# A change to a kernel

A Trainium2 kernel in raw Bass. Each change is traced through the code before it is run; then its result is given, and at the end why.

## The inputs

From the reference program:

~~~python
D_MODEL = 1024
BATCH = 1
SEQ = 512
DEPTH = 2
N_MIXERS = 2
POOL_WINDOWS = (2, 4, 8, 16)
N_POOL_GROUPS = len(POOL_WINDOWS)
POOL_GROUP_DIM = D_MODEL // N_POOL_GROUPS
HEAD_DIM = 64
N_HEADS = D_MODEL // HEAD_DIM
DIL_CONFIGS = ((128, 1), (512, 4), (2048, 16))
N_DIL_GROUPS = len(DIL_CONFIGS)
ATTN_WIDTH = N_HEADS * HEAD_DIM
QKV_WIDTH = N_DIL_GROUPS * 3 * ATTN_WIDTH
D_FF = 2816
MACARON_WEIGHT = 0.5
ALPHA = (2.0 * DEPTH) ** 0.25
BETA = (8.0 * DEPTH) ** -0.25
LN_EPS = 1e-5
MASK_VALUE = -1e30
N_A = DEPTH // 2
N_B = DEPTH - N_A
N_META = 16
A_EXPAND = 128
A_HEADS = D_MODEL // A_EXPAND
A_DV = D_MODEL // A_HEADS
A_CHUNK = 64
B_HEADS = 16
B_HDIM = D_MODEL // B_HEADS
Q_BLOCK = 128
FG_BIAS_INIT = 2.0
D_FF_2 = ((8 * D_MODEL // 3 + 63) // 64) * 64
CONV_W = 3
EPS = 1e-6
_drawn_inputs = setup_inputs
def setup_inputs(seed=0):
    out = dict(first_inputs(seed))
    for name, value in second_inputs(seed + 1).items():
        if name != "x":
            out[name + "_2"] = value
    return out
def setup_inputs(seed=0):
    import zlib
    import numpy as np
    out = dict(_drawn_inputs(seed))
    spreads = {}
    factors = {}
    for name, (base, spread) in spreads.items():
        noise = np.random.default_rng([zlib.crc32(name.encode()), seed]).standard_normal(out[name].shape)
        drawn = base * np.exp(spread * noise) if base else spread * noise
        out[name] = jnp.asarray(drawn.astype(out[name].dtype))
    for name, factor in factors.items():
        out[name] = (out[name] * factor).astype(out[name].dtype)
    return out
~~~

## The kernel

This version passes the check below. Parts that the changes do not touch are left out, as marked.

~~~python
from contextlib import ExitStack
import numpy as np
import concourse.bass as bass
from concourse import mybir
F32 = mybir.dt.float32
F32R = mybir.dt.float32r
ACT = mybir.ActivationFunctionType
ALU = mybir.AluOpType
AX_X = mybir.AxisListType.X
P = 128
D = 1024
KD = D // P
S = 512
# ... lines 14 to 16 left out
KF = FF // P
FF2 = 2752
RING = 4
AHEAD = 2
ALPHA = 4.0 ** 0.25
LN_EPS = 1e-5
# ... lines 23 to 29 stand in the diff
HD = 64
DIL = ((64, 1), (64, 4), (64, 16))
R4 = 4
NI = S // R4
MASKED = -1e30
CH = 64
# ... lines 36 to 39 left out
def param_columns():
    out = {}
    at = 0
    sizes = [(f"ln_{what}{l}{j}", KD) for l in range(2) for j in range(3) for what in ("gain", "bias")]
# ... lines 44 to 51 left out
PARAM, N_PARAM = param_columns()
# ... lines 53 to 57 left out
N_BIAS = 4 * WIN
# ... lines 59 to 89 left out
def plan():
    stages = []
    at = dict(
        u0=0,
# ... lines 94 to 97 left out
        x0=0,
        n0=0,
        g0=0,
        q0=0,
        p0=0,
        c0=0,
        j0=0,
        w0=0,
# ... lines 106 to 111 stand in the diff
    def add(kind, counts={}, **more):
        lead = stages[-1].get("lead", 0) if stages else 0
        held = [st["halved"] for st in stages if "halved" in st][-1:] or [0]
        stages.append(dict(kind=kind, led=max(0, lead - AHEAD), held=held[0], **at, **more))
        for key, n in counts.items():
            at[key + "0"] += n
    def down(kind, units, chunks, lead, **more):
        halved = LATE[len(chunks)]
        sums = dict(q=1 + 2 * (KD + halved), p=KD + halved) if kind == "project" else \
            dict(j=1 + KD + halved, w=KD + halved)
        add(kind, dict(u=units, t=KD, z=halved, e=halved * len(chunks), **sums, **more.pop("counts")),
# ... lines 123 to 129 stand in the diff
    def project2(units, chunks, lead, after, *outs):
        down("project2", units, chunks, lead, counts=dict(v=1, a=2 * KD, **inputs(*outs)), after=after, outs=outs)
    def ffn2(l, lead, after, *outs):
        add("glu2", dict(u=2 * KF, t=2 * KF, c=KF, h=KF), l=l)
        project2(3 * KD, K_CHUNKS, lead, after, *outs)
    def ffn1(l, j, lead):
        add("glu", dict(u=2 * KF, t=2 * KF, g=KF, h=KF))
        project("h", 0, K_CHUNKS, 0.5, l, j, lead)
    add("load", dict(x=2 * KD), lead=4)
    ffn1(0, 0, lead=4)
    add("pool_in", dict(u=KD, t=KD, h=KD))
    add("pool_group", dict(u=2, t=KD, h=KD))
    project("h", KD, (KD,), 1.0, 0, 1, lead=4)
    ffn1(0, 2, lead=4)
    ffn1(1, 0, lead=4)
    add("attend1", dict(u=9 * KD, t=9 * KD, x=KD))
    project("x", 0, (KD,), 1.0, 1, 1, lead=4)
    ffn1(1, 2, lead=2)
# ... lines 148 to 158 left out
STAGES, UNITS = plan()
def weight_stream(w):
# ... lines 161 to 164 left out
    at = 0
# ... lines 166 to 206 left out
    def ffn2(l):
        both, down = w["ffn_w_up_2"][l], w["ffn_w_down_2"][l]
# ... lines 209 to 226 left out
def build(nc, wstream, xT, metaT, params, consts, out):
    with ExitStack() as ctx:
        top = [0]
        def at(name, shape, dt=F32, offset=None):
            size = -(-int(np.prod(shape[1:])) * 4 // 64) * 64
            if offset is None:
                offset = top[0]
                top[0] += size
            assert base + offset + size <= nc.sbuf_usable_end, (name, offset, size)
            return nc.alloc_sbuf_tensor_at(name, shape, dt, offset=base + offset)
        def sem(name):
            return ctx.enter_context(nc.semaphore(name))
# ... lines 239 to 242 left out
        res = at("res", [P, KD, T])
        x_hi = at("x_hi", [P, KD, T], F32R)
        x_lo_at = top[0]
        x_lo = at("x_lo", [P, KD, T], F32R)
        par = at("par", [P, N_PARAM])
        ident = at("ident", [P, P])
        mean_w = at("mean_w", [P, P])
# ... lines 250 to 256 stand in the diff
        pair = at("pair", [P, 2, T])
        upad2 = at("upad2", [P, 2, T + 2])
        hidden0 = top[0]
        h_hi = at("h_hi", [P, KF, T], F32R)
        h_lo = at("h_lo", [P, KF, T], F32R)
        top[0] = hidden0 + 2 * KD * T * 4
# ... lines 263 to 276 left out
        bias = at("bias", [P, N_BIAS])
# ... lines 278 to 317 left out
        f_probT = at("f_probT", [P, 2, 5, P], offset=mixer0)
        f_prob = pair
        ps = ctx.enter_context(nc.psum_tensor("ps", [P, 8, 512], F32))
        s_load = [sem(f"s_load{i}") for i in range(RING)]
        s_init = sem("s_init")
        s_x = [[sem(f"s_x{h}{k}") for k in range(KD // 2)] for h in range(2)]
        s_tab = sem("s_tab")
        s_hi = sem("s_hi")
        s_lo = sem("s_lo")
        s_unit = sem("s_unit")
        s_evac = sem("s_evac")
        s_silu = sem("s_silu")
        s_hhi = sem("s_hhi")
        s_hlo = sem("s_hlo")
        s_sq = sem("s_sq")
        s_sum = sem("s_sum")
        s_za = sem("s_za")
# ... lines 335 to 345 stand in the diff
        s_eps = sem("s_eps")
        s_pad = sem("s_pad")
        s_win = sem("s_win")
        A = {name: sem("s_a_" + name) for name in (
            "vtr", "val", "score", "add", "top", "wide", "far", "top_all", "scoreT", "addT", "x",
            "exp", "pv", "rec", "att")}
# ... lines 352 to 385 left out
        def half_cols(tok, h):
            c0, n = half_of(tok, h)
            return slice(c0, c0 + n)
        def half_bank(slot, tok, h):
            return ps[:, 2 * slot + h, 0:half_of(tok, h)[1]]
        def beside(st, k, tile=None, split=None):
            two = (3, 6) if st["kind"] == "project2" else (2, 5)
            tiles, units = ({-1: (0, 1), two[0]: (2,), two[1]: (3,)},) * 2 \
                if len(st["chunks"]) == 1 else ({4: (0,)}, {0: (1,), 3: (2,), 5: (3,)})
            for q in tiles.get(k, ()) if tile else ():
                tile(q)
            for j in units.get(k, ()) if split else ():
                if j < st["lead"]:
                    u = st["u0"] + len(st["chunks"]) * KD + j
                    split(u, u % RING)
        def own_units(st):
            n = len(st["chunks"])
            return range(st["u0"] + n * (KD - st["halved"]) + AHEAD,
# ... lines 404 to 411 stand in the diff
            return ap.rearrange("p (i r) -> p i r", r=R4)
        def past(eng, s, n):
            if not (isinstance(n, int) and n < 1):
                eng.wait_ge(s, n)
        def window(b):
            return max(P * b - HD, 0), min(P * b + P + HD, S)
# ... lines 418 to 426 left out
        def chunk_width(c):
            return sum(n for _, n, _ in chunk_parts(c))
# ... lines 429 to 448 left out
        def _(sp):
# ... lines 450 to 459 left out
            for dst, src in ((par[:, :], params), (ident[:, :], consts[:, C_ID:C_ID + P]),
# ... lines 461 to 463 left out
                sp.dma_start(dst, src).then_inc(s_init, 16)
# ... lines 465 to 473 left out
            for h in range(2):
                c0, n = half_of(T, h)
                skip = META if h == 0 else 0
                for k in range(0, KD, 2):
                    sp.wait_ge(s_add, STAGES[-1]["a0"] - 2 * KD + KD * h + k + 2)
                    sp.dma_start(out.rearrange("(k p) t -> p k t", p=P)[:, k:k + 2, c0 + skip - META:c0 + n - META],
                                 res[:, k:k + 2, c0 + skip:c0 + n]).then_inc(s_out, 16)
            sp.wait_ge(s_out, KD * 16)
        @block.tensor
        def _(pe):
# ... lines 484 to 491 left out
            def unit(u, slot, tile_slot, tok, src, k0, kn, first=True, last=True, ready=None, between=None):
                pe.wait_ge(s_lo, u + 1)
                for k in range(kn):
# ... lines 495 to 499 left out
                    if k == kn - 1:
                        m.then_inc(s_unit, 1)
# ... lines 502 to 504 left out
            def first_units(st, count, tok):
# ... lines 506 to 510 left out
                x0 = st["x0"] - 2 * KD
# ... lines 512 to 516 left out
                for group, k, j in ((g, k, j) for g in groups for k in range(KD) for j in g):
                    if k == 0:
                        pe.wait_ge(s_lo, st["u0"] + j + 1)
                    if j == 0:
                        pe.wait_ge(s_xhi, x0 + k + 1)
# ... lines 522 to 525 left out
                for k in range(KD):
                    pe.wait_ge(s_xlo, x0 + k + 1)
# ... lines 528 to 531 left out
                for group, k, j in ((g, k, j) for g in groups for k in range(KD) for j in g):
                    if j == 0:
                        pe.wait_ge(s_xlo, x0 + KD + k + 1)
# ... lines 535 to 537 left out
                    if k == KD - 1:
                        m.then_inc(s_unit, 1)
# ... lines 540 to 548 left out
            def project(st):
                chunks, tok, halved = st["chunks"], T if st["kind"] == "project2" else S, st["halved"]
# ... lines 551 to 754 left out
            def hgrn(st):
# ... lines 756 to 803 left out
                def step(n, odd, before, before2):
                    start = isinstance(n, int) and n == 0
                    if start:
                        first_units(st, 2, T)
                    for j in range(2 if start else 0, 4):
                        u, t = st["u0"] + 4 * n + j, st["t0"] + 4 * n + j
                        pe.wait_ge(s_evac, t - 1)
                        unit(u, (st["u0"] + j) % RING, j % 2, T, x_src, 0, KD)
                        if j == 0 and before2:
                            mean_square(n - 2)
                        if j >= 1 and before:
                            (turn_and_score, state_steps, outputs)[j - 1](n - 1)
# ... lines 816 to 934 left out
        def _(act):
            def split(u, slot):
# ... lines 937 to 939 left out
                if not (isinstance(u, int) and u < RING):
                    act.wait_ge(s_unit, u - RING + 1)
                act.activation(w_hi[:, slot], raw[:, slot], ACT.Copy).then_inc(s_hi, 1)
# ... lines 943 to 949 left out
            def load(st):
                split(0, 0)
                for h in range(2):
                    for k in range(KD):
                        if k % 2 == 0:
                            act.wait_ge(s_x[h][k // 2], 16)
                        act.activation(x_hi[:, k, half_cols(S, h)], res[:, k, half_cols(S, h)], ACT.Copy)\
                            .then_inc(s_xhi, 1)
# ... lines 958 to 961 left out
            def glu(st):
                def body(i):
                    for f in range(2):
# ... lines 965 to 968 left out
                        act.wait_ge(s_unit, st["u0"] + 4 * i + 2 * f + 1)
# ... lines 970 to 975 left out
                        act.activation(h_hi[:, bass.ds(k, 1), META:T].rearrange("p a t -> p (a t)"),
                                       pair[:, f, META:T], ACT.Copy).then_inc(s_hhi, 1)
# ... lines 978 to 980 left out
            def project(st):
                chunks, full, m = st["chunks"], KD - st["halved"], st["halved"]
                def square(k, h, before):
                    act.wait_ge(s_sum, st["q0"] + 1 + 2 * before)
                    c = slice(META, T) if h is None else half_cols(S, h)
                    act.activation(pair[:, 0, c], res[:, k, c], ACT.Square).then_inc(s_sq, 1)
# ... lines 987 to 993 stand in the diff
                    act.activation(r, r, ACT.Ln).then_inc(s_var, 1)
                    act.wait_ge(s_var, v + 4)
                    act.activation(r, r, ACT.Exp, scale=-0.5).then_inc(s_var, 1)
# ... lines 997 to 1020 stand in the diff
                    for c in range(len(chunks)):
                        split_ahead(st, k, len(chunks), c)
                    act.wait_ge(s_evac, st["t0"] + k + 1)
                    square(k, None, k)
                for u in own_units(st):
# ... lines 1026 to 1031 left out
                for k in range(KD):
                    affine(0, k)
                    beside(st, k, late_tile, split)
                root(1)
                for k in range(KD):
                    affine(1, k)
            def pool_in(st):
                for n in range(KD):
                    split_ahead(st, 0, 1, n)
                    act.wait_ge(s_unit, st["u0"] + n + 1)
# ... lines 1042 to 1050 left out
            def high_mixed(n):
                act.wait_ge(s_win, win_steps(n + 1))
                act.activation(h_hi[:, n, META:T], pair[:, n % 2, META:T], ACT.Copy).then_inc(s_hhi, 1)
            def pool_group(st):
                for v in range(2):
                    split(st["u0"] + v + AHEAD, (st["u0"] + v + AHEAD) % RING)
                    act.wait_ge(s_unit, st["u0"] + v + 1)
                    for n in range(4 * v, 4 * v + 4):
                        act.wait_ge(s_hlo, st["h0"] + n - 1)
                        act.activation(pair[:, n % 2, META:T], psv(n % RING), ACT.Copy,
                                       scale=par_of("pool_scale", n)).then_inc(s_evac, 1)
                        act.wait_ge(s_evac, st["t0"] + n + 1)
                        act.activation(h_hi[:, KD + n, META:T], pair[:, n % 2, META:T], ACT.Copy).then_inc(s_hhi, 1)
            def attend1(st):
                def take(p, j):
                    w = 9 * p + j
                    act.wait_ge(s_unit, st["u0"] + w + 1)
# ... lines 1068 to 1079 left out
                    scale = HD ** -0.5 if j in (0, 2, 4) else 1.0
                    act.activation(dst, src, ACT.Copy, scale=scale).then_inc(s_evac, 1)
# ... lines 1082 to 1120 left out
                for k in range(KD):
                    act.wait_ge(A["att"], 2 * k + 2)
                    act.activation(x_hi[:, k, META:T], att[:, k, :], ACT.Copy).then_inc(s_xhi, 1)
            def glu2(st):
                def high(k, h):
                    act.wait_ge(s_h, h + 1)
                    act.activation(h_hi[:, bass.ds(k, 1), :].rearrange("p a t -> p (a t)"), pair[:, 1, :],
                                   ACT.Copy).then_inc(s_hhi, 1)
                def body(i):
                    for f in range(2):
# ... lines 1131 to 1134 left out
                        act.wait_ge(s_unit, st["u0"] + 4 * i + 2 * f + 1)
                        if not (isinstance(c, int) and c < 1):
                            act.wait_ge(s_cv, 6 * c - 3)
                        act.activation(sbv(upad2[:, 0, 2:], T), psv(slot, T), ACT.Copy).then_inc(s_evac, 1)
# ... lines 1139 to 1141 left out
                        act.wait_ge(s_unit, st["u0"] + 4 * i + 2 * f + 2)
                        past(act, s_cv, 6 * c)
                        act.activation(sbv(upad2[:, 1, 2:], T), psv(slot + 1, T), ACT.Copy).then_inc(s_evac, 1)
# ... lines 1145 to 1150 left out
            def project2(st):
                chunks, full, m = st["chunks"], KD - st["halved"], st["halved"]
                def take(k, h, before):
                    act.wait_ge(s_sum2, st["j0"] + 1 + before)
# ... lines 1155 to 1161 left out
                    act.activation(dst, src, ACT.Copy).then_inc(s_za if h == 0 else s_evac, 1)
                def late_tile(q):
                    act.wait_ge(s_unit, st["u0"] + len(chunks) * (full + q + 1))
                    take(full + q, 1, full + m + q)
                load_log_exp()
                for k in range(full):
                    for c in range(len(chunks)):
                        split_ahead(st, k, len(chunks), c)
                    act.wait_ge(s_unit, st["u0"] + len(chunks) * (k + 1))
# ... lines 1171 to 1173 left out
                for q in range(m):
                    act.wait_ge(s_ua, st["e0"] + len(chunks) * (q + 1))
# ... lines 1176 to 1222 left out
            def hgrn(st):
# ... lines 1224 to 1267 left out
                def step(n, odd, before, before2):
                    if before:
                        load_log_exp()
                        decays(n - 1)
                    take(n, odd, 0)
                    if before2:
                        root(n - 2)
                        high(n - 2)
                    take(n, odd, 1)
                    if before:
                        copies(n - 1)
                    take(n, odd, 2)
                    take(n, odd, 3)
                    if before:
                        squares(n - 1)
# ... lines 1283 to 1299 left out
            def fox_values(st):
                z = f_b[:, :, :]
                for n in range(1 + KD):
                    split(st["u0"] + n + AHEAD, (st["u0"] + n + AHEAD) % RING)
                    act.wait_ge(s_unit, st["u0"] + n + 1)
                    src = psv(n % 2, T)
                    if n == 0:
                        act.activation(sbv(z[:, 0, :], T), src, ACT.Identity,
                                       bias=par[:, PARAM["fg_b"]:PARAM["fg_b"] + 1]).then_inc(s_evac, 1)
# ... lines 1309 to 1311 left out
                    act.activation(h_hi[:, v, :], h_mix[:, v, :], ACT.Copy).then_inc(s_hhi, 1)
                    if v >= 2:
                        act.wait_ge(FX["vtr"], v - 1)
                    act.activation(sbv(pair[:, v % 2, :], T), src, ACT.Copy).then_inc(s_evac, 1)
                    if n == 1:
                        act.wait_ge(FX["c"], 1)
                        act.activation(z[:, 1, :], z[:, 1, :], ACT.Exp, scale=-1.0).then_inc(FX["c"], 1)
# ... lines 1319 to 1321 left out
            def fox(st):
# ... lines 1323 to 1345 left out
                def pair_step(p, q, buf, jobs):
                    for c in range(1, 2 * KD + 1):
                        if c % KD == 0:
# ... lines 1349 to 1351 left out
                            act.wait_ge(s_unit, st["u0"] + v + 1)
                            if not (isinstance(p, int) and p < 2):
                                act.wait_ge(FX["score"], NJ * (p - 1))
                            act.activation(sbv(f_qk[:, buf, j, :], T), psv(0, T), ACT.Copy,
                                           scale=HD ** -0.5 if j else 1.0).then_inc(s_evac, 1)
# ... lines 1357 to 1368 left out
                act.wait_ge(s_unit, st["u0"] + 2 * KD)
                for k in range(KD):
                    act.wait_ge(FX["oe"], 5 * (k + 1))
                    act.activation(h_hi[:, k, :], f_o[:, k, :], ACT.Copy).then_inc(s_hhi, 1)
# ... lines 1373 to 1379 left out
        def _(dve):
            def split(u, slot):
# ... lines 1382 to 1384 left out
                if not (isinstance(u, int) and u < RING):
                    dve.wait_ge(s_unit, u - RING + 1)
# ... lines 1387 to 1393 left out
            def load(st):
                dve.memset(eps[:, 0:1], EPS).then_inc(s_eps, 1)
                split(0, 0)
                for h in range(2):
                    for k in range(KD):
                        dve.wait_ge(s_xhi, KD * h + k + 1)
                        c = half_cols(S, h)
                        dve.tensor_tensor(x_lo[:, k, c], res[:, k, c], x_hi[:, k, c].bitcast(F32), ALU.subtract)\
                            .then_inc(s_xlo, 1)
# ... lines 1403 to 1406 left out
            def glu(st):
                def body(i):
                    for f in range(2):
# ... lines 1410 to 1413 left out
                        dve.wait_ge(s_unit, st["u0"] + 4 * i + 2 * f + 2)
                        dve.tensor_tensor(pair[:, f, META:T], pair[:, f, META:T], psv(slot), ALU.mult)\
# ... lines 1416 to 1419 left out
                        dve.tensor_tensor(h_lo[:, h, META:T].rearrange("p a t -> p (a t)"), pair[:, f, META:T],
                                          h_hi[:, h, META:T].rearrange("p a t -> p (a t)").bitcast(F32),
                                          ALU.subtract).then_inc(s_hlo, 1)
                body(0)
                with dve.Fori(1, KF // 2) as i:
                    body(i)
            def project(st):
                chunks, full, m = st["chunks"], KD - st["halved"], st["halved"]
# ... lines 1428 to 1434 stand in the diff
                    z = res[:, k, c]
                    dve.scalar_tensor_tensor(out=z, in0=src, scalar=st["coef"], in1=z, op0=ALU.mult, op1=ALU.add)\
                        .then_inc(taken, 1)
                    dve.wait_ge(taken, count)
                    dve.wait_ge(s_sum, cleared + 2 * before)
                    dve.tensor_tensor(sums[:, 0, c], sums[:, 0, c], z, ALU.add).then_inc(s_sum, 1)
                    dve.wait_ge(s_sq, st["p0"] + before + 1)
                    dve.tensor_tensor(sums[:, 1, c], sums[:, 1, c], pair[:, 0, c], ALU.add).then_inc(s_sum, 1)
                def late_tile(q):
                    dve.wait_ge(s_unit, st["u0"] + len(chunks) * (full + q + 1))
                    take(full + q, 1, full + m + q, s_evac, st["t0"] + full + q + 1)
                def variance(h):
                    v, r = 10 * st["n0"] + 5 * h, rstd[:, half_cols(S, h)]
                    dve.wait_ge(s_var, v + 1)
                    dve.wait_ge(s_stat, 4 * st["n0"] + 2 * h + 2)
                    dve.tensor_tensor(r, ps[:, 2 + h, 0:S // 2], pair[:, 1, half_cols(S, h)], ALU.subtract)\
# ... lines 1451 to 1486 stand in the diff
                    dve.wait_ge(s_unit, st["u0"] + len(chunks) * (k + 1))
                    take(k, None, k, s_evac, st["t0"] + k + 1)
                for u in own_units(st):
                    split(u, u % RING)
                for q in range(m):
                    dve.wait_ge(s_ua, st["e0"] + len(chunks) * (q + 1))
# ... lines 1493 to 1506 stand in the diff
                    g = n // 2
                    w, done = POOL_WINDOWS[g], win_steps(n)
                    h = w // 2
                    dve.wait_ge(s_evac, st["t0"] + n + 1)
                    src, width, step = upad[:, n % 2, PAD - h:PAD - h + S + w - 1], S + w - 1, 1
                    while step < w:
                        width = S + w - 2 * step
# ... lines 1514 to 1516 left out
                        dve.tensor_tensor(dst, src[:, 0:width], src[:, step:step + width], ALU.add).then_inc(s_win, 1)
                        src, step, done = dst, 2 * step, done + 1
                    dve.wait_ge(s_win, done)
                    dst = win[:, done % 2, 0:S]
                    dve.tensor_tensor(dst, src, invc[:, g, :], ALU.mult).then_inc(s_win, 1)
                    done += 1
                    dve.wait_ge(s_win, done)
                    dve.tensor_tensor(pair[:, n % 2, META:T], dst, upad[:, n % 2, PAD:PAD + S], ALU.subtract)\
                        .then_inc(s_win, 1)
                def low(n):
                    dve.wait_ge(s_hhi, st["h0"] + n + 1)
                    dve.tensor_tensor(h_lo[:, n, META:T], pair[:, n % 2, META:T], h_hi[:, n, META:T].bitcast(F32),
                                      ALU.subtract).then_inc(s_hlo, 1)
# ... lines 1530 to 1536 left out
            def pool_group(st):
                for v in range(2):
                    split(st["u0"] + v + AHEAD, (st["u0"] + v + AHEAD) % RING)
                    for n in range(4 * v, 4 * v + 4):
                        dve.wait_ge(s_hhi, st["h0"] + n + 1)
                        dve.tensor_tensor(h_lo[:, KD + n, META:T], pair[:, n % 2, META:T],
                                          h_hi[:, KD + n, META:T].bitcast(F32), ALU.subtract).then_inc(s_hlo, 1)
            def attend1(st):
# ... lines 1545 to 1558 left out
                def tops(p, c):
# ... lines 1560 to 1565 left out
                    for half in range(2):
                        x = biased[:, half, c % 2, :]
                        dve.scalar_tensor_tensor(out=x[:, 0:n], in0=chunk_bias(c), scalar=slope(p, half),
                                                 in1=ps[:, score_bank(c, half), 0:n], op0=ALU.mult, op1=ALU.add)\
                            .then_inc(A["add"], 1)
                    for half in range(2):
                        x = biased[:, half, c % 2, :]
                        dve.wait_ge(A["add"], 8 * p + 2 * c + half + 1)
# ... lines 1574 to 1587 left out
                def shift(p, c):
# ... lines 1589 to 1597 left out
                    for half in range(2):
# ... lines 1599 to 1602 left out
                        if c < 2:
# ... lines 1604 to 1606 left out
                            dve.tensor_tensor(x4, x4, tops_of, ALU.subtract).then_inc(A["x"], 1)
# ... lines 1608 to 1613 left out
                def normalise(p, half):
                    o, total = head(half), head(1 - half)
                    dve.wait_ge(A["pv"], 2 * p + half + 1)
                    dve.reciprocal(recip[o, :], ps[total, 6 + half, :]).then_inc(A["rec"], 1)
                    dve.wait_ge(A["rec"], 2 * p + half + 1)
                    dve.tensor_tensor(att[o, p, :].rearrange("p (i r) -> p r i", r=R4),
                                      ps[o, 6 + half, :].rearrange("p (r i) -> p r i", r=R4),
                                      recip[o, :].rearrange("p (r i) -> p r i", r=R4), ALU.mult).then_inc(A["att"], 1)
# ... lines 1622 to 1658 left out
                for k in range(KD):
                    dve.wait_ge(s_xhi, st["x0"] + k + 1)
                    dve.tensor_tensor(x_lo[:, k, META:T], att[:, k, :], x_hi[:, k, META:T].bitcast(F32),
                                      ALU.subtract).then_inc(s_xlo, 1)
            def glu2(st):
# ... lines 1664 to 1676 left out
                def low(k):
                    dve.wait_ge(s_hhi, st["h0"] + k + 1)
                    h = bass.ds(k, 1)
                    dve.tensor_tensor(h_lo[:, h, :].rearrange("p a t -> p (a t)"), pair[:, 1, :],
                                      h_hi[:, h, :].rearrange("p a t -> p (a t)").bitcast(F32),
                                      ALU.subtract).then_inc(s_hlo, 1)
# ... lines 1683 to 1705 left out
            def project2(st):
                chunks, full, m = st["chunks"], KD - st["halved"], st["halved"]
# ... lines 1708 to 1715 left out
                def normalise(h, k):
                    c = half_cols(T, h)
                    if k == 0:
                        dve.wait_ge(s_root1, 4 * st["v0"] + 2 * h + 2)
                    dve.scalar_tensor_tensor(out=mix[:, k, c], in0=mix[:, k, c], scalar=par_of(st["after"], k),
                                             in1=rstd[:, c], op0=ALU.mult, op1=ALU.mult).then_inc(s_mx, 1)
# ... lines 1722 to 1757 left out
            def hgrn(st):
# ... lines 1759 to 1813 left out
                    dve.tensor_tensor(g_atm[:, :], g_atm[:, :], g_keep[0:META, 1, 0:META], ALU.max).then_inc(G["at"], 1)
# ... lines 1815 to 1847 left out
                def step(n, odd, before, before2):
                    if before:
                        decays(n - 1)
                    split(st["u0"] + 4 * n + 0 + AHEAD, (st["u0"] + 0 + AHEAD) % RING)
                    if before2:
                        with_eps(n - 2)
                        finish(n - 2, odd)
                    split(st["u0"] + 4 * n + 1 + AHEAD, (st["u0"] + 1 + AHEAD) % RING)
                    forget(n)
                    if before:
                        clip(n - 1)
                    split(st["u0"] + 4 * n + 2 + AHEAD, (st["u0"] + 2 + AHEAD) % RING)
                    if before:
                        states(n - 1)
                    split(st["u0"] + 4 * n + 3 + AHEAD, (st["u0"] + 3 + AHEAD) % RING)
                    if before:
                        take(n - 1)
                bounds()
                dve.wait_ge(G["tab"], 32)
                dve.tensor_scalar(g_keep[:, 1, :], g_keep[:, 0, :], -1.0, None, ALU.mult).then_inc(G["neg"], 1)
# ... lines 1868 to 1883 left out
            def fox_values(st):
# ... lines 1885 to 1887 left out
                def gates(step):
                    if step == 0:
                        dve.wait_ge(s_evac, st["t0"] + 1)
                        dve.scalar_tensor_tensor(out=z[:, 1, :], in0=z[:, 0, :], scalar=-1.0, in1=z[:, 0, :],
                                                 op0=ALU.mult, op1=ALU.max).then_inc(FX["c"], 1)
                    if step == 1:
                        dve.wait_ge(FX["c"], 2)
                        dve.tensor_scalar(z[:, 1, :], z[:, 1, :], 1.0, None, ALU.add).then_inc(FX["c"], 1)
                    if step == 2:
                        dve.wait_ge(FX["c"], 4)
                        dve.scalar_tensor_tensor(out=z[:, 1, :], in0=z[:, 0, :], scalar=0.0, in1=z[:, 1, :],
                                                 op0=ALU.min, op1=ALU.subtract).then_inc(FX["c"], 1)
# ... lines 1900 to 1908 left out
                def query_input(k):
                    if k < KD:
                        dve.scalar_tensor_tensor(out=h_mix[:, k, :], in0=res[:, k, :], scalar=par_of("norm10", k),
                                                 in1=rstd[:, :], op0=ALU.mult, op1=ALU.mult).then_inc(s_y, 1)
                    if k >= 1:
                        dve.wait_ge(s_hhi, st["h0"] + k)
                        dve.tensor_tensor(h_lo[:, k - 1, :], h_mix[:, k - 1, :], h_hi[:, k - 1, :].bitcast(F32),
                                          ALU.subtract).then_inc(s_hlo, 1)
# ... lines 1917 to 1928 left out
            def fox(st):
# ... lines 1930 to 1934 left out
                def job(p, m, only_from=0):
# ... lines 1936 to 1958 left out
                    if only_from < 3 and back(p, m, 2):
# ... lines 1960 to 1963 left out
                        dve.tensor_scalar(f_otok[:, b, half * HD:(half + 1) * HD], ps[:, 7, 0:HD],
                                          stat[:, 4 + mm % 2:5 + mm % 2], None, ALU.mult).then_inc(FX["on"], 1)
# ... lines 1966 to 1993 left out
                for k in range(KD):
                    dve.wait_ge(s_hhi, st["h0"] + k + 1)
                    dve.tensor_tensor(h_lo[:, k, :], f_o[:, k, :], h_hi[:, k, :].bitcast(F32), ALU.subtract)\
                        .then_inc(s_hlo, 1)
            run = dict(load=load, glu=glu, project=project, pool_in=pool_in,
                       pool_group=pool_group, attend1=attend1, glu2=glu2, project2=project2,
                       renorm=renorm, hgrn=hgrn, fox_values=fox_values, fox=fox)
            for st in STAGES:
                if st["kind"] in run:
                    run[st["kind"]](st)
        @block.gpsimd
        def _(pool):
            def load(st):
# ... lines 2007 to 2031 stand in the diff
                    pool.memset(upad[:, :, :], 0.0).then_inc(s_pad, 1)
                    pool.dma_start(invc[:, :, :], consts[:, C_POOL:C_POOL + 4 * S].rearrange("p (g s) -> p g s", g=4))\
                        .then_inc(s_tab, 16)
                if st["kind"] == "hgrn":
                    pool.wait_ge(s_xlo, st["x0"])
                    pool.dma_start(g_chunk[:, :], consts[:, C_CHUNK:C_CHUNK + T]).then_inc(G["tab"], 16)
                    pool.dma_start(g_keep[:, 0, :], consts[:, C_KEEP:C_KEEP + S]).then_inc(G["tab"], 16)
                if st["kind"] == "fox_values":
                    pool.wait_ge(s_xlo, st["x0"])
                    pool.dma_start(f_mask[:, :], consts[:, C_CAUSAL:C_CAUSAL + P]).then_inc(FX["tab"], 16)
                if st["kind"] == "glu2" and not st["c0"]:
# ... lines 2043 to 2048 stand in the diff
    out = np.zeros((P, N_PARAM), np.float32)
    def put(name, v):
        n = -(-v.size // P)
        padded = np.zeros(n * P, np.float32)
        padded[:v.size] = v
        out[:, PARAM[name]:PARAM[name] + n] = padded.reshape(n, P).T
    for l in range(2):
        for j in range(3):
            put(f"ln_gain{l}{j}", w["ln_gain"][l, j])
            put(f"ln_bias{l}{j}", w["ln_bias"][l, j])
# ... lines 2059 to 2089 left out
~~~

## The check

Each version is built for the chip and then run in the instruction-level simulator with its race detector on. The run must end, and the outputs must be finite and agree with the reference within bounds. A version can fail by a data race, a semaphore race, a deadlock, NaN or inf, wrong values, a read of memory that it has not written, or a refusal by the build. The simulator fills memory that was never written with NaN and refuses most reads of bytes that still belong to an earlier tile. The race detector takes semaphore waits and drains, with what follows from them, as order. Queue order serves between TensorE's matmuls and transposes, except in the row-tile case below; on another engine it does not order a compute instruction's write after an earlier compute instruction's read, whatever the distance. It also counts as data races, when nothing orders them, two engines on one PSUM bank and 32-partition quadrant, reads included; two matmuls from different row tiles of one tiling mode into one bank and quadrant; and two Pool instructions in which different Q7 cores both read or both write the same 16 partitions, the cores being counted from each operand's start partition. A wait on an engine's compute instruction covers its earlier compute instructions. Most reads of SBUF or PSUM bytes last written under another tensor's name are refused, padding included.

## Change 1, to the kernel above

~~~diff
--- before.py
+++ after.py
@@ -23,7 +23,6 @@
 EPS = 1e-6
 POOL_WINDOWS = (2, 4, 8, 16)
 PAD = 8
-ON_SCALAR = (3, 7)
 LATE = {1: 4, 3: 1}
 K_CHUNKS = (8, 8, 6)
 HEADS = 16
@@ -106,6 +105,7 @@
         v0=0,
         a0=0,
         i0=0,
+        f0=0,
         s0=0,
         y0=0,
     )
@@ -123,7 +123,7 @@
             chunks=chunks, halved=halved, lead=lead, **more)
     def project(source, src0, chunks, coef, l, j, lead):
         scaled = (l, j) != (1, 2)
-        down("project", len(chunks) * KD, chunks, lead, counts=dict(n=1, x=2 * KD * scaled), source=source,
+        down("project", len(chunks) * KD, chunks, lead, counts=dict(n=1, x=2 * KD * scaled, f=2 * KD * scaled), source=source,
              src0=src0, coef=coef, l=l, j=j, scaled=scaled)
     def inputs(*outs):
         return dict(i=1, s=2 * KD, y=2 * KD, x=2 * KD) if outs else {}
@@ -250,7 +250,6 @@
         slopes = at("slopes", [P, HEADS])
         stat = at("stat", [P, 8])
         eps = at("eps", [P, 2])
-        scaled = at("scaled", [P, 2 * 3 * 2 * KD])
         mixer0 = top[0]
         sums = at("sums", [P, 2, T])
         rstd = at("rstd", [P, T])
@@ -335,11 +334,11 @@
         s_ua = sem("s_ua")
         s_stat = sem("s_stat")
         s_var = sem("s_var")
-        s_cen = sem("s_cen")
+        s_mean = sem("s_mean")
+        s_scl = sem("s_scl")
         s_nrm = sem("s_nrm")
         s_aff = sem("s_aff")
-        s_affs = sem("s_affs")
-        s_affv = sem("s_affv")
+        s_fin = sem("s_fin")
         s_xhi = sem("s_xhi")
         s_xlo = sem("s_xlo")
         s_res = sem("s_res")
@@ -404,8 +403,6 @@
                          st["u0"] + n * KD + (st["lead"] > 0 and n * st["halved"] < RING))
         def par_of(name, k):
             return par[:, PARAM[name] + k:PARAM[name] + k + 1]
-        def scaled_of(name, k):
-            return scaled[:, PARAM[name] + k:PARAM[name] + k + 1]
         def by_residue(ap):
             return ap.rearrange("p (r i) -> p i r", r=R4)
         def in_order(ap):
@@ -987,7 +984,6 @@
                 def root(h):
                     v = 10 * st["n0"] + 5 * h
                     act.wait_ge(s_stat, 4 * st["n0"] + 2 * h + 1)
-                    act.activation(sums[:, 0, half_cols(S, h)], ps[:, h, 0:S // 2], ACT.Copy)
                     act.activation(pair[:, 1, half_cols(S, h)], ps[:, h, 0:S // 2], ACT.Square).then_inc(s_var, 1)
                     act.wait_ge(s_var, v + 3)
                     r = rstd[:, half_cols(S, h)]
@@ -997,24 +993,17 @@
                 def affine(h, k):
                     n = 2 * KD * st["n0"] + KD * h + k + 1
                     r = res[:, k, half_cols(S, h)]
-                    gain, bias = f"ln_gain{st['l']}{st['j']}", f"ln_bias{st['l']}{st['j']}"
+                    offset = par_of(f"ln_bias{st['l']}{st['j']}", k)
                     act.wait_ge(s_nrm, n)
                     if not st["scaled"]:
-                        act.activation(r, r, ACT.Identity, bias=par_of(bias, k), scale=par_of(gain, k))\
-                            .then_inc(s_aff, 1)
+                        act.activation(r, r, ACT.Identity, bias=offset).then_inc(s_aff, 1)
                         return
-                    act.activation(x_hi[:, k, half_cols(S, h)], r, ACT.Identity, bias=par_of(bias, k),
-                                   scale=par_of(gain, k)).then_inc(s_xhi, 1)
-                    if k not in ON_SCALAR:
-                        return
-                    act.wait_ge(s_xhi, st["x0"] + KD * h + k + 1)
-                    act.activation(r, r, ACT.Identity, bias=scaled_of(bias, k), scale=scaled_of(gain, k))\
-                        .then_inc(s_affs, 1)
+                    act.activation(x_hi[:, k, half_cols(S, h)], r, ACT.Identity, bias=offset).then_inc(s_xhi, 1)
                 def late_tile(q):
                     act.wait_ge(s_evac, st["t0"] + full + q + 1)
                     square(full + q, 1, full + m + q)
                 if not st["n0"]:
-                    act.wait_ge(s_res, KD + 1)
+                    act.wait_ge(s_res, KD)
                     act.wait_ge(s_eps, 1)
                 load_log_exp()
                 for k in range(full):
@@ -1428,7 +1417,9 @@
                 cleared = st["q0"] + 1
                 dve.memset(sums[:, :, :], 0.0).then_inc(s_sum, 1)
                 if not st["n0"]:
-                    dve.wait_ge(s_res, KD + 1)
+                    dve.wait_ge(s_res, KD)
+                else:
+                    dve.wait_ge(s_fin, st["f0"])
                 def take(k, h, before, taken, count):
                     c = slice(META, T) if h is None else half_cols(S, h)
                     src = psv(k % RING) if h is None else half_bank(k % RING, S, h)
@@ -1451,36 +1442,38 @@
                         .then_inc(s_var, 1)
                     dve.wait_ge(s_var, v + 2)
                     dve.tensor_scalar(r, r, 0.0, LN_EPS, ALU.max, ALU.add).then_inc(s_var, 1)
-                def normalise(h, k):
+                def mean_over_deviation(h):
+                    c = half_cols(S, h)
+                    dve.wait_ge(s_var, 10 * st["n0"] + 5 * h + 5)
+                    dve.scalar_tensor_tensor(out=sums[:, 0, c], in0=ps[:, h, 0:S // 2], scalar=-1.0, in1=rstd[:, c],
+                                             op0=ALU.mult, op1=ALU.mult).then_inc(s_mean, 1)
+                def scale(h, k):
+                    c, gain = half_cols(S, h), par_of(f"ln_gain{st['l']}{st['j']}", k)
+                    dve.scalar_tensor_tensor(out=res[:, k, c], in0=res[:, k, c], scalar=gain, in1=rstd[:, c],
+                                             op0=ALU.mult, op1=ALU.mult).then_inc(s_scl, 1)
+                def centre(h, k):
                     n, c = 2 * KD * st["n0"] + KD * h + k + 1, half_cols(S, h)
                     if k == 0:
-                        dve.wait_ge(s_var, 10 * st["n0"] + 5 * h + 5)
-                    dve.wait_ge(s_cen, n)
-                    dve.tensor_tensor(res[:, k, c], res[:, k, c], rstd[:, c], ALU.mult).then_inc(s_nrm, 1)
-                def affine(h, k):
-                    if not 0 <= k < KD or not st["scaled"] or k in ON_SCALAR:
-                        return
-                    c, gain, bias = half_cols(S, h), f"ln_gain{st['l']}{st['j']}", f"ln_bias{st['l']}{st['j']}"
-                    dve.wait_ge(s_xhi, st["x0"] + KD * h + k + 1)
-                    dve.tensor_scalar(res[:, k, c], res[:, k, c], scaled_of(gain, k), scaled_of(bias, k),
-                                      ALU.mult, ALU.add).then_inc(s_affv, 1)
+                        dve.wait_ge(s_mean, 2 * st["n0"] + h + 1)
+                    dve.wait_ge(s_scl, n)
+                    dve.scalar_tensor_tensor(out=res[:, k, c], in0=sums[:, 0, c],
+                                             scalar=par_of(f"ln_gain{st['l']}{st['j']}", k), in1=res[:, k, c],
+                                             op0=ALU.mult, op1=ALU.add).then_inc(s_nrm, 1)
                 def low(h, k):
                     if k < 0 or not st["scaled"]:
                         return
                     c = half_cols(S, h)
-                    if k in ON_SCALAR:
-                        dve.wait_ge(s_affs, len(ON_SCALAR) * (2 * st["n0"] + h) + ON_SCALAR.index(k) + 1)
-                    else:
-                        dve.wait_ge(s_affv, (KD - len(ON_SCALAR)) * (2 * st["n0"] + h) +
-                                    sum(i not in ON_SCALAR for i in range(k + 1)))
-                    dve.scalar_tensor_tensor(out=x_lo[:, k, c], in0=res[:, k, c], scalar=1.0 / ALPHA,
-                                             in1=x_hi[:, k, c].bitcast(F32), op0=ALU.mult, op1=ALU.subtract)\
+                    dve.wait_ge(s_xhi, st["x0"] + KD * h + k + 1)
+                    dve.scalar_tensor_tensor(out=x_lo[:, k, c], in0=res[:, k, c],
+                                             scalar=par_of(f"ln_bias{st['l']}{st['j']}", k),
+                                             in1=x_hi[:, k, c].bitcast(F32), op0=ALU.add, op1=ALU.subtract)\
                         .then_inc(s_xlo, 1)
                 def step(h, k):
+                    if k < KD - 1:
+                        scale(h, k + 1)
                     if k < KD:
-                        normalise(h, k)
-                    affine(h, k - 1)
-                    low(h, k - 2)
+                        centre(h, k)
+                    low(h, k - 1)
                 for k in range(full):
                     for c in range(len(chunks)):
                         split_ahead(st, k, len(chunks), c)
@@ -1493,14 +1486,17 @@
                     take(full + q, 0, full + q, s_za, st["z0"] + q + 1)
                 variance(0)
                 beside(st, -1, late_tile)
+                mean_over_deviation(0)
+                scale(0, 0)
                 for k in range(KD):
                     step(0, k)
                     beside(st, k - 1, split=split)
                     beside(st, k, late_tile)
                 step(0, KD)
-                step(0, KD + 1)
                 variance(1)
-                for k in range(KD + 2):
+                mean_over_deviation(1)
+                scale(1, 0)
+                for k in range(KD + 1):
                     step(1, k)
             def pool_in(st):
                 def mixed(n):
@@ -2007,25 +2003,25 @@
                 for k in range(KD):
                     pool.wait_ge(s_xlo, KD + k + 1)
                     pool.tensor_scalar(res[:, k, META:T], res[:, k, META:T], ALPHA, None, ALU.mult).then_inc(s_res, 1)
-                pool.wait_ge(s_init, 5 * 16)
-                pool.tensor_scalar(scaled[:, :], par[:, 0:2 * 3 * 2 * KD], ALPHA, None, ALU.mult).then_inc(s_res, 1)
-            def centre(st):
+            def residual(st):
+                if not st["scaled"]:
+                    return
+                pool.wait_ge(s_unit, st["u0"] + len(st["chunks"]) * KD + RING + 1)
                 for h in range(2):
-                    c = half_cols(S, h)
-                    pool.wait_ge(s_var, 10 * st["n0"] + 5 * h + 1)
                     for k in range(KD):
-                        pool.tensor_tensor(res[:, k, c], res[:, k, c], sums[:, 0, c], ALU.subtract).then_inc(s_cen, 1)
+                        r = res[:, k, half_cols(S, h)]
+                        pool.wait_ge(s_xlo, st["x0"] + KD * h + k + 1)
+                        pool.tensor_scalar(r, r, par_of(f"ln_bias{st['l']}{st['j']}", k), ALPHA,
+                                           ALU.add, ALU.mult).then_inc(s_fin, 1)
             def add_mixed(st):
                 for h in range(2):
                     c = half_cols(T, h)
                     for k in range(KD):
                         pool.wait_ge(s_mx, st["a0"] + KD * h + k + 1)
                         pool.tensor_tensor(res[:, k, c], res[:, k, c], mix[:, k, c], ALU.add).then_inc(s_add, 1)
-            for st in STAGES:
+            for before, st in zip([None] + STAGES, STAGES):
                 if st["kind"] == "load":
                     load(st)
-                if st["kind"] == "project":
-                    centre(st)
                 if st["kind"] == "project2":
                     add_mixed(st)
                 if st["kind"] == "pool_in":
@@ -2043,6 +2039,8 @@
                     pool.memset(upad2[:, :, 0:2], 0.0).then_inc(s_zero, 1)
                 if st["kind"] == "attend1":
                     pool.dma_start(bias[:, :], consts[:, C_BIAS:C_BIAS + N_BIAS]).then_inc(s_tab, 16)
+                if before and before["kind"] == "project":
+                    residual(before)
 def win_steps(n):
     return sum(POOL_WINDOWS[k // 2].bit_length() - 1 + 2 for k in range(n))
 def table(w):
~~~

### Trace

1. The hunks in order.
   - `ON_SCALAR` goes.
   - The plan gains counter `f0`, and a scaled project adds `f=2 * KD * scaled`, that is 16.
   - The buffer `scaled` (96 columns) goes, with `scaled_of`.
   - Semaphores `s_cen`, `s_affs`, `s_affv` become `s_mean`, `s_scl`, `s_fin`.
   - ACT `root` loses the copy of PSUM bank h into `sums[:, 0]`; ACT `affine` keeps only a bias; the wait on `s_res` falls to KD.
   - DVE gets `mean_over_deviation`, `scale`, `centre`, a new `low`, a new `step` and a wait on `s_fin`.
   - Pool loses the `s_init` wait, the `scaled` product and `centre`. It gains `residual(before)`, run after the next stage's own Pool work.

2. Counters. The projects come in the order (0,0), (0,1), (0,2), (1,0), (1,1), (1,2). Their `f0` values are 0, 16, 32, 48, 64, 80. The first has `n0` 0 and waits `s_res` for 8, which Pool's load loop reaches with its 8 products. The second waits `s_fin` for 16, and `residual` gives 2*8 increments per scaled project. The last waits for 80 = 5*16. Its own `residual` returns early because `scaled` is false. Supply equals demand.

3. Does Pool's `s_unit` wait hang? The target is `u0 + len(chunks)*KD + RING + 1`, five units into the next stage. `down` counts `len(chunks) * KD` units for a project, so the offset is right. The next stages are `pool_in` (8 units), glu (16), glu (16), `attend1` (72) and glu (16), all at least 5.
   - In `pool_in`, units drain through `upad`, whose memset Pool issues before `residual`.
   - In `attend1`, the `bias` DMA is also issued first.
   - None of the printed ACT or DVE bodies of these stages waits on `s_fin`; only the following project does. Pool cannot close a cycle here.

4. Can Pool write `res` while another engine reads it? Pool waits `s_xlo` at `x0 + KD*h + k + 1`. DVE `low(h, k)` emits those in exactly that order: `step(0,1)` gives tile 0, `step(0,8)` gives tile 7, then `step(1,1)` begins half 1. `low` itself waited `s_xhi` for the same index, so ACT's read of that slice is finished too. The next readers are DVE `take`, behind `s_fin >= f0`, and ACT `square`, behind `s_evac` or, for the first halves of the halved tiles, `s_za`, both of which follow `take`. The slice is ordered on both sides.

5. DVE chain, first trip, h=0, n0=0. `variance(0)` emits `s_var` 2 and 3, ACT emits 4 and 5, and `mean_over_deviation(0)` waits for 5. It reads bank 0 and writes `sums[:, 0, c]`. `scale(0,0)` gives `s_scl` 1. `step(0,0)` issues `scale(0,1)`, then `centre(0,0)` waits `s_mean >= 1` and `s_scl >= 1`. A middle trip, k=3, issues `scale` for tile 4, then `centre` waits `s_scl >= 4`, then `low(0,2)` waits `s_xhi >= x0+3`. The last `centre`, k=7, waits 8 with no further `scale`. For h=1 the values are 9 to 16 and `s_mean >= 2`. Each value is reached before it is needed.

6. Interleaving with ACT. Could a late tile block both? `beside(st, 2, late_tile)` on DVE needs ACT's `square`, which follows `affine(0,2)`, which needs the third `s_nrm` of its project from `step(0,2)`, issued earlier on DVE. `low(0, k-1)` needs only the preceding affine. Before the loop, `variance(0)` supplies `root(0)`, and the tiles of `beside(-1)` come before `mean_over_deviation`, which needs only `root(0)` to finish. There is no cycle.

7. PSUM bank h is now read later, by DVE, after the rsqrt. Might TensorE overwrite it or collide with it?
   - While half 0 is handled, late second halves go to `half_bank(slot, tok, 1)`, odd banks 1, 3, 5, 7. The mean for h=0 is in bank 0.
   - For h=1, bank 1 is live. The printed waits of `first_units` start its first-half work on `s_xhi` `x0+k+1`, after `s_mean` of half 0. Its final group waits `s_xlo` at `x0+KD+k+1`, after `centre(1, ...)` and therefore after bank 1's read.
   - ACT's read of bank h ended at the first `s_var` increment.
   The Trainium skill's rule that engines must be kept apart by bank and quadrant is met on these lines. The exact output lines of `first_units` are left out.

8. `sums` reuse. PE's reads end before `s_stat`, on which both variance and root waited, so the overwrite is ordered. The next `dve.memset(sums...)` follows DVE's own `centre` reads. DVE queue order would not serve, but the last `low` waits `s_xhi`, which ACT emits after `s_nrm` of the last `centre`. `rstd` is likewise safe: the last `centre` waited the last `scale`.

9. Operand legality. `mean_over_deviation` has one PSUM input and one SBUF input, within the limit of one PSUM tensor input that the Trainium skill's PSUM page gives. `scale`, `centre` and `low` have SBUF tensors and a `[P, 1]` fp32 scalar, all from partition 0. Pool's `tensor_scalar` touches SBUF only, with one pointer scalar and one immediate. Each Pool core stays within its own partitions.

10. Values. `res*gain*rstd + (-mean*rstd)*gain` is the normalised value times gain. `x_hi` rounds that plus bias, `x_lo` takes the rest, and Pool stores `(res + bias)*ALPHA`. The former code stored the same product by scaled gain and bias. The unscaled last stage adds the bias in place under `s_aff`.

11. The removed `pool.wait_ge(s_init, 5 * 16)`. Do readers of `par` still have an order after its DMA? DVE's `scale` comes after `s_stat`, so after TensorE consumed `mean_w`, one of the constants. ACT's affine is later still, and Pool later again. The initial wait of TensorE stands in left-out lines, so this order is not visible. A wait before using `mean_w` would carry all the readers of `par`. No printed line shows a fault.

12. Weighing. Sites 2 to 10 close on counted waits. The riskiest new access is Pool's in-place write of `res` during the next stage; it is closed by `pool.wait_ge(s_xlo, ...)` before it and `dve.wait_ge(s_fin, st["f0"])` after it. The remaining doubt is the `s_init` order, a possible race on `par`. The forecast is a pass.

Verdict before the run: it passes the check (chance of passing: 82 in 100).

### Result

The version failed with a data race.

~~~text
RaceCondition: Single-core race (core 0)
WRITE(h_hi_65) without proper synchronization with prior op WRITE(invc_67) that updates s_tab to 16, but this WRITE only waited on s_tab >= 0. The prior op is SDMA packets on SWDGE queue 0 (qPoolDynamic) engines 0,1,2,3,4,5,6,7,8,9,10,11,12,13,14,15 (#0 on engine 0).
Prior Instruction I-25897 :  PL DMACopy out=[dt.float32@invc_67_set:[[2048, 128], [1, 2048]]] in=[dt.float32@consts_set+256:[[4512, 128], [1, 2048]]] queue=qPoolDynamic mode=Copy oob_is_err=True cce_op=AluOpType.bypass single_packet=False ant_dge_precooked=False  update:S[s_tab]+=16
Current Instruction I-16412 : ACT Activation out=[dt.float32r@h_hi_65_set:R[Activation_tmp_16410][[11616, 128], [1, 512]]] in=[dt.float32@pair_63_set+16:[[1056, 128], [1, 512]], 0, 1, 0] func=ActivationFunctionType.Copy  update:S[s_hhi]++1
~~~

## Trying a fix

The message sets the Pool queue's DMA into `invc_67` (s_tab += 16) against an ACT write of `h_hi_65`; the write knows only s_tab >= 0. `h_hi` and `h_lo` overrun the mark `hidden0 + 2 * KD * T * 4` to which `top[0]` is reset, so the tables likely share their tail. The writer's register address and 512 columns fit the loop of `glu`. The deleted `centre` held Pool until the project's statistics existed. Now `residual(before)` runs after the `pool_in` work, so Pool goes from `load` straight to the memset and DMA while the first `glu` fills `h_hi`. A repair must hold Pool until project (0,0) has read it; `s_xlo >= st["x0"]` does, as for `hgrn`. The `bias` DMA of `attend1` has the same slip.

~~~diff
--- before.py
+++ after.py
@@ -2026,4 +2026,5 @@
                     add_mixed(st)
                 if st["kind"] == "pool_in":
+                    pool.wait_ge(s_xlo, st["x0"])
                     pool.memset(upad[:, :, :], 0.0).then_inc(s_pad, 1)
                     pool.dma_start(invc[:, :, :], consts[:, C_POOL:C_POOL + 4 * S].rearrange("p (g s) -> p g s", g=4))\
@@ -2039,4 +2040,5 @@
                     pool.memset(upad2[:, :, 0:2], 0.0).then_inc(s_zero, 1)
                 if st["kind"] == "attend1":
+                    pool.wait_ge(s_xlo, st["x0"])
                     pool.dma_start(bias[:, :], consts[:, C_BIAS:C_BIAS + N_BIAS]).then_inc(s_tab, 16)
                 if before and before["kind"] == "project":
~~~

At `pool_in`, `x0` is 32: 16 from `load` and 16 from project (0,0). DVE's last `low` brings `s_xlo` there, after waits covering every unit that read `h_hi` and `h_lo`. At `attend1` it is 80, reached before that stage adds its own. Neither project needs Pool's later work, so no cycle appears. The remaining risk is a fault hidden so far, chiefly the order of the `par` DMA after the removed `s_init` wait. A pass is likely. Chance of passing: 80 in 100.

The patched version passed the check.

The run confirms that the two waits remove the reported race and bring no deadlock. It does not prove the `bias` hunk alone: the wait is lost there too, but the lines that fix where `bias` lies are partly left out, so no printed line or message shows that it overlaps the hidden tiles. Nor does it prove anything on a chip, where the patched version was not run. The patch cures the fault. It gives up some overlap: the reads of `h_hi` and `h_lo` end before the normalisation that `s_xlo` also covers is over. Of the two tiles, `h_hi` crosses the mark and `h_lo` lies wholly past it.

## Why change 1 failed

The rule comes from the check: a DMA and an engine that write the same bytes need an order from semaphore waits or drains, with what follows from them. Before the change the `upad` memset and the `invc` DMA were held by `pool.wait_ge(s_var, 10 * st["n0"] + 5 * h + 1)` in `centre`, reached for h=1 only after that project's units.

A chip is harmed: the engines run independently, by the Trainium skill's architecture page, and an early `invc` would be overwritten by hidden values.

The trace in hindsight. Step 3 went wrong. It met the lines, "whose memset Pool issues before `residual`" and "the `bias` DMA is also issued first", but asked only about deadlock. It never asked what now holds those writes back. Step 1 noted that Pool loses `centre`, yet no step listed the `s_var` waits that went with it; step 11 examined only the lost `s_init` wait.

The printed Pool loop shows nothing executed in glu or project before `pool_in`, and the printed rewind of `top[0]` shows that storage over the hidden tiles is reused. Together they put the early writes under suspicion before the run.

Step 12 then ranked the `res` write as riskiest and named the `s_init` order as the remaining doubt, so it passed over the unheld memset and DMA, and its pass forecast was false. The `s_init` wait of step 11 is still absent from the patched version, which passed in the simulator. Step 3 also miscounted glu: the plan adds `u=2 * KF`, which is 44 units and not 16, though its "all at least 5" still holds. The other counts in steps 2 to 5 hold on recount.

To carry over. When a change removes an engine's work from a stage, list the waits that went with it and check what then holds back that engine's next memset or DMA, above all where a rewound allocator lays its target over a buffer that earlier stages still use.
